# A change to a kernel

A Trainium2 kernel in Tile. Each change is traced through the code before it is run; then its result is given, and at the end why.

## The inputs

From the reference program:

~~~python
D_MODEL = 1024
BATCH = 1
SEQ = 1024
DEPTH = 2
HEAD_DIM = 64
N_HEADS_A = 8
N_HEADS_B = 8
N_KV_HEADS_B = 2
DILATED_BRANCHES = ((128, 1), (512, 4), (2048, 16))
WINDOW_B = 128
REL_BUCKETS = 32
REL_MAX_DIST = 1024
N_REL_HEADS = N_HEADS_A + N_HEADS_B
D_ATTN_IN = (3 * N_HEADS_A + N_HEADS_B + 2 * N_KV_HEADS_B) * HEAD_DIM
D_ATTN_OUT = (N_HEADS_A + N_HEADS_B) * HEAD_DIM
RWKV_HEAD = 64
RWKV_HEADS = D_MODEL // RWKV_HEAD
DECAY_LORA = 64
AAA_LORA = 64
GATE_LORA = 128
D_FF = 4 * D_MODEL
N_ATTN_LAYERS = (DEPTH + 1) // 2
N_RWKV_LAYERS = DEPTH // 2
NORM_EPS = 1e-6
GN_EPS = 64e-5
NEG_INF = -1e30
kernel_name = 'hybrid_dilated_swa_rwkv7_encoder'
F32 = jnp.float32
_drawn_inputs = setup_inputs
def setup_inputs(seed: int = 0) -> dict:
    key = jax.random.key(seed)
    ks = iter(jax.random.split(key, 40))
    def nrm(shape, scale):
        return scale * jax.random.normal(next(ks), shape, F32)
    NA, NR, D = N_ATTN_LAYERS, N_RWKV_LAYERS, D_MODEL
    return {
        'x': nrm((BATCH, SEQ, D), 1.0),
        'rel_table': nrm((REL_BUCKETS, N_REL_HEADS), 0.5),
        'norm_g': 1.0 + nrm((DEPTH, 4, D), 0.05),
        'attn_w_in': nrm((NA, D, D_ATTN_IN), D ** -0.5),
        'attn_sink': nrm((NA, N_HEADS_B), 0.5),
        'attn_w_out': nrm((NA, D_ATTN_OUT, D), D_ATTN_OUT ** -0.5),
        'rk_mu_prev': jax.random.uniform(next(ks), (NR, 6, D), F32, 0.0, 0.5),
        'rk_mu_next': jax.random.uniform(next(ks), (NR, 6, D), F32, 0.0, 0.5),
        'rk_w_r': nrm((NR, D, D), D ** -0.5),
        'rk_w_k': nrm((NR, D, D), D ** -0.5),
        'rk_w_v': nrm((NR, D, D), D ** -0.5),
        'rk_w_o': nrm((NR, D, D), D ** -0.5),
        'rk_k_k': 0.85 + nrm((NR, D), 0.05),
        'rk_k_a': 1.0 + nrm((NR, D), 0.05),
        'rk_r_k': nrm((NR, RWKV_HEADS, RWKV_HEAD), 0.1),
        'rk_gn_w': 1.0 + nrm((NR, D), 0.05),
        'rk_gn_b': nrm((NR, D), 0.02),
        'rk_w0': -2.0 + nrm((NR, 2, D), 1.0),
        'rk_w1': nrm((NR, 2, D, DECAY_LORA), D ** -0.5),
        'rk_w2': nrm((NR, 2, DECAY_LORA, D), 0.1 * DECAY_LORA ** -0.5),
        'rk_a0': nrm((NR, 2, D), 0.5),
        'rk_a1': nrm((NR, 2, D, AAA_LORA), D ** -0.5),
        'rk_a2': nrm((NR, 2, AAA_LORA, D), 0.5 * AAA_LORA ** -0.5),
        'rk_g1': nrm((NR, 2, D, GATE_LORA), D ** -0.5),
        'rk_g2': nrm((NR, 2, GATE_LORA, D), GATE_LORA ** -0.5),
        'mlp_w1': nrm((DEPTH, D, D_FF), D ** -0.5),
        'mlp_w2': nrm((DEPTH, D_FF, D), D_FF ** -0.5),
    }
def setup_inputs(seed=0):
    import zlib
    import numpy as np
    out = dict(_drawn_inputs(seed))
    spreads = {}
    factors = {'attn_sink': 8.0, 'rk_gn_b': 5.948, 'rk_w1': 5.927, 'rk_w2': 6.125}
    for name, (base, spread) in spreads.items():
        noise = np.random.default_rng([zlib.crc32(name.encode()), seed]).standard_normal(out[name].shape)
        drawn = base * np.exp(spread * noise) if base else spread * noise
        out[name] = __import__('jax').numpy.asarray(drawn.astype(out[name].dtype))
    for name, factor in factors.items():
        out[name] = (out[name] * factor).astype(out[name].dtype)
    return out
~~~

## The kernel

This version passes the check below. Parts that the changes do not touch are left out, as marked.

~~~python
import numpy as np
from contextlib import ExitStack
import concourse.bass as bass
import concourse.tile as tile
from concourse import mybir
F32 = mybir.dt.float32
F32R = mybir.dt.float32r
AF = mybir.ActivationFunctionType
ALU = mybir.AluOpType
AX = mybir.AxisListType
PSUM = bass.MemoryType.PSUM
DRAM = bass.MemoryType.DRAM
P = 128
T = 1024
# ... lines 15 to 20 left out
def fsl(i, n):
    return slice(i * n, (i + 1) * n)
class Ctx:
    pass
def setup_consts(tc, ctx, ap):
    nc = tc.nc
    g = Ctx()
    cp = ctx.enter_context(tc.tile_pool(name="consts", bufs=1))
    g.ident = cp.tile([P, P], F32, name="ident")
    nc.sync.dma_start(out=g.ident, in_=ap["c_ident"])
# ... lines 31 to 42 left out
def norm_feed(tc, g, es, grow, put, bank=None):
    nc = tc.nc
    sp = es.enter_context(tc.tile_pool(name="nf", bufs=2, side="right"))
    if bank is None:
        pp = es.enter_context(tc.tile_pool(name="nfp", bufs=2, space=PSUM, side="right"))
        bank = lambda: pp.tile([P, 512], F32, tag="pt", name="pt")
    grow_t = sp.tile([P, D], F32, name="ngrow", bufs=1)
    nc.gpsimd.dma_start(out=grow_t, in_=grow.partition_broadcast(P))
    def feed(tt, h):
# ... lines 52 to 55 left out
        nc.vector.scalar_tensor_tensor(out=un, in0=h, scalar=r, in1=grow_t, op0=ALU.mult, op1=ALU.mult)
        for hf in range(2):
            ps = bank().rearrange("p (k t) -> p k t", t=P)
            for k4 in range(4):
                nc.tensor.transpose(ps[:, k4, :], un[:, fsl(4 * hf + k4, P)], g.ident)
            put(tt, fsl(hf, 4), ps)
    return feed
def split_u(tc, es, es_f, g, grow):
# ... lines 64 to 67 left out
    def put(tt, kts, ps):
        o = (slice(None), kts, fsl(tt, P))
        nc.scalar.activation(uhi[o], ps, AF.Copy)
# ... lines 71 to 76 left out
def split_w(nc, raw, hi, lo):
    nc.scalar.activation(hi, raw, AF.Copy)
# ... lines 79 to 86 left out
def factor(nc, term, blocks, x_tile, hi, lo, add, sub):
# ... lines 88 to 90 left out
        add.tensor_tensor(out=y, in0=x, in1=blocks[term[2]], op=ALU.add if term[1] == "+" else ALU.subtract)
        x = y
    nc.scalar.activation(hi, x, AF.Copy)
    sub.tensor_tensor(out=lo, in0=x, in1=hi, op=ALU.subtract)
def mlp_u(tc, g, es_t, es_u, es_f, grow):
# ... lines 96 to 101 left out
    def put(tt, kts, ps):
        nc.scalar.activation(u[:, kts, fsl(tt, P)], ps, AF.Copy)
        if tt < 4 and kts.start == 0:
            hi, lo = (t[:, :, fsl(tt, P)] for t in r.t[2])
            nc.scalar.activation(hi, ps, AF.Copy)
# ... lines 107 to 126 left out
def mlp(tc, g, es_t, es_u, mu, mj, h_dram, w1, w2, grow, tail):
    nc = tc.nc
    NP = FF // P // 2
    dve, pool = nc.vector, nc.gpsimd
    with ExitStack() as es:
        dp = es.enter_context(tc.tile_pool(name="m_hd", bufs=1, space=DRAM))
        hd = [dp.tile([P, 2, T], F32, name=f"hd{p}") for p in range(NP)]
        pw = es.enter_context(tc.tile_pool(name="m_w3", bufs=1))
        p1 = es.enter_context(tc.tile_pool(name="m_p1", bufs=1))
        ps = [es.enter_context(tc.tile_pool(name=f"m_ps{i}", bufs=n, space=PSUM, side=s))
              for i, (n, s) in enumerate(((6, "left"), (2, "right")))]
# ... lines 138 to 145 left out
        hp, w2s = {}, {}
        HTAG = (2, 3, 0, 1, 4, 5, 2, 3, 0, 1, 4, 5, 0, 2, 3, 2)
        def load2(s):
            if s < NP and s not in w2s:
# ... lines 150 to 152 left out
                if s >= 4:
                    hp[s] = p2t(f"h{HTAG[s]}")
                    nc.sync.dma_start(out=hp[s], in_=hd[p])
# ... lines 156 to 167 left out
        hs, ch = {}, {}
        def run1(p, m, w):
            c = ch.setdefault(p, {})
# ... lines 171 to 175 left out
            if m in (2, 5):
                c[m] = p1.tile([P, 512], F32, tag=f"q{m}", name="q", bufs=2)
                nc.scalar.activation(c[m], bank, AF.Copy)
# ... lines 179 to 201 left out
            if m == 6 and p < NP - 4:
                nc.sync.dma_start(out=hd[p], in_=hs[p])
# ... lines 204 to 232 left out
        hp.update({s: hs[order[s]] for s in range(4)})
# ... lines 234 to 239 left out
        def prep2(s, m, c):
            ab = [hp[s][:, f, fsl(t, 512)] for t in range(2) for f in range(2)]
# ... lines 242 to 251 left out
        def take(m):
            for i, sign in Seven.TO[m]:
                for j in range(4):
                    a = acc[i][:, j]
                    if i not in begun:
                        nc.scalar.activation(a, banks[j], AF.Copy)
# ... lines 258 to 281 left out
        for s in range(cuts[-1], NP):
# ... lines 283 to 294 left out
            for h in range(2):
                for f in range(2):
                    for x, (hi, lo), e in ((w2s, t[1], pool), (hp, t[0], dve)):
                        x, hi, lo = x[s][:, f, fsl(h, 512)], hi[f][h], lo[f][h]
                        nc.scalar.activation(hi, x, AF.Copy)
# ... lines 300 to 303 left out
        bk = {}
        def product(tt):
            bk[tt] = [pm() for _ in range(2)]
            n, o = tt // 4, fsl(tt % 4, P)
            for i, (a, b) in enumerate(fac):
                for f in range(2):
                    for h in range(2):
                        mm3(nc, bk[tt][h], a[0][f][n][:, o], a[1][f][n][:, o], b[0][f][h], b[1][f][h],
                            i + f == 0, i == len(fac) - 1 and f == 1)
        st = {}
        def sums(tt):
# ... lines 315 to 322 left out
            for h in range(2):
                dve.tensor_tensor(out=y[h], in0=y[h], in1=bk[tt][h], op=ALU.add)
# ... lines 325 to 327 left out
        def residual(tt):
            hr, sq, y, r = st[tt]
            for h in range(2):
                o = fsl(h, 512)
                dve.scalar_tensor_tensor(out=sq[:, o], in0=y[h], scalar=r, in1=grow_t[:, o], op0=ALU.mult, op1=ALU.mult)
# ... lines 333 to 347 left out
def bias_tables(tc, es, ap, bd_a, bd_b):
    nc = tc.nc
    sp = es.enter_context(tc.tile_pool(name="bt", bufs=1))
    pp = es.enter_context(tc.tile_pool(name="btp", bufs=2, space=PSUM))
    dp = es.enter_context(tc.tile_pool(name="btd", bufs=1, space=DRAM))
    row = dp.tile([16, NA + WB], F32, name="bd_r")
# ... lines 354 to 362 left out
        ps = pp.tile([P, 512], F32, tag="ps", name="ps")
# ... lines 364 to 370 left out
def skew(bd, h, off, pitch, rows, cols):
    base = bd[h]
    return bass.AP(base.tensor, base.offset + off + rows - 1, [[pitch - 1, rows], [1, cols]])
def attention(tc, g, ap, ocd):
    nc = tc.nc
    with ExitStack() as es:
        dp = es.enter_context(tc.tile_pool(name="a_d", bufs=1, space=DRAM))
# ... lines 378 to 402 left out
                    ps = pp.tile([P, 512], F32, tag="ps", name="ps")
# ... lines 404 to 410 left out
        cp = es.enter_context(tc.tile_pool(name="a_c", bufs=2))
# ... lines 412 to 414 left out
        sp = es.enter_context(tc.tile_pool(name="a_s", bufs=5))
# ... lines 416 to 430 left out
        def make_q(widx):
            qs = [qp.tile([P, T], F32R, tag=f"q{j}", name=f"q{j}") for j in range(2)]
            for half, ps in project(widx):
                for j in range(2):
                    a, b = fsl(j, HD), fsl(1 - j, HD)
                    o = qs[j][:, fsl(half, 512)]
                    nc.scalar.activation(o[a], ps[a], AF.Copy, scale=-0.125)
                    nc.vector.scalar_tensor_tensor(out=o[b], in0=ps[a], scalar=-0.125, in1=o[a],
                                                   op0=ALU.mult, op1=ALU.subtract)
            return qs
        def make_k(widx):
            ks = [qp.tile([P, T], F32R, tag=f"k{j}", name=f"k{j}") for j in range(2)]
            kl = [qp.tile([P, T], F32R, tag=f"kl{j}", name=f"kl{j}") for j in range(2)]
            for half, ps in project(widx):
                hs = fsl(half, 512)
                for j in range(2):
                    a, b = fsl(j, HD), fsl(1 - j, HD)
                    nc.scalar.activation(ks[j][a, hs], ps[a], AF.Copy)
                    nc.vector.tensor_tensor(out=kl[j][a, hs], in0=ps[a], in1=ks[j][a, hs], op=ALU.subtract)
                    nc.scalar.activation(ks[j][b, hs], ps[a], AF.Copy)
# ... lines 451 to 454 left out
        def banded(tiles, q, k, bias, vtile, vcols, mneg, sink=None, W=256):
            po = None
            for i, (qsl, ksl, blocks, boff) in enumerate(tiles):
# ... lines 458 to 463 left out
                s = sp.tile([P, W], F32, tag="S", name="S")
                nc.vector.tensor_tensor_reduce(out=s[:, :n], in0=ps[:, :n], in1=bias[:, boff:boff + n], scale=1.0,
                                               scalar=BIGNEG, op0=ALU.add, op1=ALU.min, accum_out=mneg[:, i:i + 1])
                if sink is not None:
# ... lines 468 to 472 left out
                for b in range(nb):
                    nc.tensor.transpose(pt[:, fsl(b, P)], s[:, fsl(b, P)], g.ident)
                nc.scalar.activation(st[:, :n], pt[:, :n], AF.Copy)
# ... lines 476 to 482 left out
        def normalise(po, j, n, out, dall):
# ... lines 484 to 487 left out
            nc.vector.tensor_tensor(out=out, in0=po[:, :n, o0:o0 + HD],
                                    in1=rec[:, :n].unsqueeze(2).to_broadcast([P, n, HD]), op=ALU.mult)
        t1 = []
        for tt in range(TT):
            k0 = min(max(0, P * tt - 64), T - 256)
            bl = (7, 8) if tt == 0 else (9, 10) if tt == TT - 1 else (tt - 1, tt)
            t1.append(((P * tt, P, 1), (k0, 256, 1), bl, k0 - P * tt + P))
        t2 = [((512 * hf + r, P, 4), (r, 256, 4), (2 * r, 2 * r + 1), P * (1 - hf)) for hf in range(2) for r in range(4)]
        t3 = [((r, P, 8), (r, P, 8), (r,), 0) for r in range(8)]
        for pr in range(4):
# ... lines 498 to 517 left out
            for j in range(2):
# ... lines 519 to 527 left out
                for tiles, bias, vt, o in ((t1, b1, v1, o1), (t2, b2, v2, o2), (t3, b3, v3, o3)):
# ... lines 529 to 554 left out
            os_ = [o[:, :, :128].rearrange("p t (h c) -> p t h c", h=2) for o in (o1, n2, n3)]
            for w, o in zip(ws, os_):
                nc.vector.tensor_tensor(out=w, in0=w, in1=sm, op=ALU.mult)
            for i in range(3):
                e = nc.vector if i == 0 else nc.gpsimd
                for j in range(2):
                    e.tensor_tensor(out=os_[i][:, :, j], in0=os_[i][:, :, j],
                                    in1=ws[i][:, :, j].unsqueeze(2).to_broadcast([P, TT, HD]), op=ALU.mult)
# ... lines 563 to 573 left out
        nc.vector.tensor_scalar(out=nsk, in0=sk, scalar1=-1.0, scalar2=None, op0=ALU.mult)
# ... lines 575 to 579 left out
        for pr in range(4):
# ... lines 581 to 584 left out
            for j in range(2):
# ... lines 586 to 591 left out
                for i0, po in banded(tb, qs[j], kb[kv], bb, vb, vcols, mneg, nsk[:, h:h + 1], 384):
# ... lines 593 to 597 left out
                    nc.vector.tensor_tensor(out=oc[:, sl, fsl(j, HD)], in0=po[:, :, o0:o0 + HD],
                                            in1=dall[:, sl].unsqueeze(2).to_broadcast([P, 4, HD]), op=ALU.mult)
            nc.sync.dma_start(out=ocd[4 + pr], in_=oc)
def mix_out(tc, g, layer, o_tile, w_dram, h_in, natural, sink):
    nc = tc.nc
    with ExitStack() as es:
# ... lines 604 to 619 left out
        def split(tt, hf):
# ... lines 621 to 623 left out
            if natural:
                src = pp.tile([P, 4, P], F32, tag="t", name="t")
                for k4 in range(4):
                    nc.tensor.transpose(src[:, k4, :], oc[:, 4 * hf + k4, :], g.ident)
            nc.scalar.activation(oh[:, ks], src, AF.Copy)
# ... lines 629 to 649 left out
        for tt in range(TT):
# ... lines 651 to 663 left out
            if tt < lead:
                y, junk = junk, [ins[tt][0][:, fsl(i, 4)] for i in range(2)]
                for i in range(2):
                    nc.scalar.activation(y[i], banks[tt][i], AF.Copy)
# ... lines 668 to 671 left out
            for i in range(2):
                o = fsl(i, 512)
                nc.vector.scalar_tensor_tensor(out=sq[:, o], in0=y[i], scalar=r, in1=grow_t[:, o], op0=ALU.mult,
                                               op1=ALU.mult)
                nc.vector.tensor_tensor(out=hr[:, o], in0=hr[:, o], in1=sq[:, o], op=ALU.add)
            sink(tt, hr)
RC = 64
HC = 8
HT = RC * HC
XP = 2 * (65 + 2 * RC)
# ... lines 682 to 684 left out
def rwkv_u(tc, g, es, ap):
# ... lines 686 to 695 left out
    nc.gpsimd.tensor_scalar(out=r.c0, in0=r.c0, scalar1=-1.0, scalar2=1.0, op0=ALU.mult, op1=ALU.add)
    def put(tt, kts, ps):
        nc.scalar.activation(u[:, kts, 1 + tt * P:1 + tt * P + P], ps, AF.Copy)
    r.put = put
    return r
def rwkv_proj(tc, g, ap, ru, dr):
    nc = tc.nc
    with ExitStack() as es:
        u, mu, c0 = ru.u, ru.mu, ru.c0
        def pool(name, bufs, side="right", st=es, space=None):
            kw = {"space": space} if space else {"side": side}
            return st.enter_context(tc.tile_pool(name=name, bufs=bufs, reuse_waits="tile", **kw))
        pc = pool("r_c", 1)
# ... lines 709 to 717 left out
        par = pc.tile([P, 9, KT], F32, name="par")
        nc.sync.dma_start(out=par, in_=ap["rk_par"])
        KK_, KA_, RK_ = 0, 1, 2
        oka = pc.tile([P, KT], F32, name="oka")
        nc.gpsimd.tensor_scalar(out=oka, in0=par[:, KA_], scalar1=-1.0, scalar2=1.0, op0=ALU.mult, op1=ALU.add)
        blk = pc.tile([P, P], F32, name="blk")
# ... lines 724 to 726 left out
        sg = [pc.tile([P, 2, T], F32R, name=f"sg{d}") for d in range(2)]
        def c64(x):
            return x.rearrange("p (c t) -> p c t", t=RC)
        def mix(c, kt, half, p, tag, bufs):
            at = lambda k: u[:, kt, half * 512 + k:half * 512 + 512 + k]
            x = psd.get("x", p0).tile([P, 512], F32, tag="x", name="x")
            nc.scalar.activation(x, at(1), AF.Copy, scale=c0[:, c, kt:kt + 1])
            for i in range(2):
                nc.vector.scalar_tensor_tensor(out=x, in0=at(2 * i), scalar=mu[:, i, c, kt:kt + 1], in1=x,
                                               op0=ALU.mult, op1=ALU.add)
            xh = p.tile([P, 512], F32R, tag=tag + "h", name=tag + "h", bufs=bufs)
            xl = p.tile([P, 512], F32R, tag=tag + "l", name=tag + "l", bufs=bufs)
            nc.scalar.activation(xh, x, AF.Copy)
            nc.vector.tensor_tensor(out=xl, in0=x, in1=xh, op=ALU.subtract)
            return xh, xl
        def stream(x_of, w, cols, tags, done):
            n = (cols.stop - cols.start) // P
            banks = [psd.get(t, pp).tile([P, 512], F32, tag=t, name="mm") for t in tags]
            for kt in range(KT):
                xh, xl = x_of(kt)
                wr = pw.tile([P, 512], F32, tag="wr", name="wr")[:, :n * P]
                nc.sync.dma_start(out=wr, in_=w[kt, :, cols])
                whi = pw.tile([P, 512], F32R, tag="wh", name="wh")[:, :n * P]
                wlo = pw.tile([P, 512], F32R, tag="wl", name="wl")[:, :n * P]
                nc.scalar.activation(whi, wr, AF.Copy)
# ... lines 752 to 759 left out
        def together(*streams):
            while next(streams[0], streams) is not streams:
# ... lines 762 to 775 left out
        def r_done(half):
            def done(pr, ps):
                o = po.tile([P, 512], F32, tag="o", name="o")
                nc.scalar.activation(o, ps, AF.Copy)
# ... lines 780 to 782 left out
        def k_done(half):
            def done(pr, ps):
                ks[pr, half] = pa.tile([P, 512], F32, tag="k", name="k", bufs=8)
                nc.scalar.activation(ks[pr, half], ps, AF.Copy)
            return done
        def v_done(half):
            def done(pr, ps):
# ... lines 790 to 792 left out
                nc.scalar.activation(o, ps, AF.Copy)
                nc.sync.dma_start(out=quad(dr.v, pr, half), in_=o)
                nc.gpsimd.tensor_tensor(out=y, in0=y, in1=o, op=ALU.mult)
                nc.sync.dma_start(out=quad(dr.y, pr, half), in_=y)
            return done
        def hidden(c, i, half):
            tgt = (tw, ta)[i]
            hs = fsl(half, 512)
            def done(_, ps):
                th = ph.tile([P, 512], F32, tag="th", name="th")
                nc.scalar.activation(th, ps, AF.Tanh if i == 0 else AF.Copy)
# ... lines 804 to 829 left out
        class Side:
# ... lines 831 to 840 left out
            def step(self):
                self.run = [x for x in self.run if next(x, 0) is None]
                for x in (self.new.pop(0) if self.new else ()):
                    if next(x, 0) is None:
                        self.run.append(x)
                return bool(self.new or self.run)
            def norm(self, nh, pr):
# ... lines 848 to 858 left out
                for c in range(4):
                    for h in range(2):
                        nc.tensor.matmul(ps[fsl(h, 64), fsl(c, P)], lhsT=rs[:, c, h:h + 1].to_broadcast([P, 64]), rhs=g.ident,
                                         start=True, stop=True)
                nc.vector.scalar_tensor_tensor(out=kk, in0=ks[pr, nh], scalar=par[:, KK_, pr:pr + 1], in1=ps,
                                               op0=ALU.mult, op1=ALU.mult)
                nc.sync.dma_start(out=quad(dr.rk, pr, nh)[:, 1], in_=kk)
            def unit(self, w, nh, pr, d):
# ... lines 867 to 877 left out
                a = pa.tile([P, HC, RC], F32, tag="a", name="a", bufs=2)
                nc.gpsimd.memset(cs[:, :, 0:1], 0.0)
                for i, (hid, o) in enumerate(((tw, rev(cs[:, :, 1:65])), (ta, rev(a)))):
# ... lines 881 to 883 left out
                    dr.last.append(nc.scalar.activation(o, c64(ps), AF.Sigmoid, bias=par[:, 5 + 2 * i + d, pr:pr + 1]))
                yield
                an = pa.tile([P, HC, RC], F32, tag="an", name="an", bufs=2)
                flat = cs.rearrange("p c t -> p (c t)")
                nc.vector.tensor_tensor_scan(out=flat, data0=m65, data1=flat, initial=0.0, op0=ALU.mult, op1=ALU.add)
                nc.vector.scalar_tensor_tensor(out=an, in0=a, scalar=-1.0, in1=rev(c64(kk)), op0=ALU.mult, op1=ALU.mult)
                nc.vector.tensor_scalar(out=a, in0=a, scalar1=par[:, KA_, pr:pr + 1], scalar2=oka[:, pr:pr + 1],
                                        op0=ALU.mult, op1=ALU.add)
                nc.gpsimd.tensor_tensor(out=a, in0=a, in1=rev(c64(k)), op=ALU.mult)
# ... lines 893 to 902 left out
                nc.scalar.activation(o, ps, AF.Copy)
                nc.sync.dma_start(out=quad(dr.g[d], pr, nh), in_=o)
                yield
                kr = pa.tile([P, 512], F32, tag="kr", name="kr", bufs=2)
                nc.vector.scalar_tensor_tensor(out=c64(kr), in0=rev(a), scalar=par[:, RK_, pr:pr + 1], in1=c64(w.r),
                                               op0=ALU.mult, op1=ALU.mult)
                ps = sm("s1")
                sd.last = nc.tensor.matmul(ps, lhsT=blk, rhs=kr, start=True, stop=True).ins
                yield
                if d == 0:
                    w.y = pa.tile([P, 512], F32, tag="y", name="y")
                nc.vector.tensor_tensor(out=w.y if d == 0 else kr, in0=ps, in1=o, op=ALU.mult)
                if d == 1:
                    nc.gpsimd.tensor_tensor(out=w.y, in0=w.y, in1=kr, op=ALU.add)
                    nc.sync.dma_start(out=quad(yb, pr, nh), in_=w.y)
        yb = dr.yb
        with ExitStack() as es_h:
            ph = pool("r_h", 2, "left", es_h)
            psd.update({n: pool(f"r_p{n}", b, st=es_h, space=PSUM) for n, b in (("s0", 1), ("s1", 1), ("x", 2))})
            for half in range(2):
                together(main(0, 0, half, 0, r_done(half)), gate_hidden(5, half))
                together(main(0, 0, half, 1, r_done(half)), hidden(1, 0, half), hidden(4, 1, half))
            del psd["x"]
        with ExitStack() as es_a:
            pa = pool("r_a", 2, "left", es_a)
            psd.update({n: pool(f"r_p{n}a", c, st=es_a, space=PSUM) for n, c in (("s0", 3), ("s1", 1))})
            sd = Side()
            def beside(main, n):
                acc = 0
                while True:
                    with (tc.issue_after(sd.last) if sd.last is not None else ExitStack()):
                        if next(main, 0) is not None:
                            return
                    acc += n
                    while acc >= 1:
                        sd.step()
                        acc -= 1
            pace = (1, 1, 1, 1.5)
            for half in range(2):
                for part in range(2):
                    beside(main(2, 1, half, part, k_done(half)), pace[2 * half + part - 1])
                    sd.part(half, range(4 * part, 4 * part + 4))
            beside(main(3, 2, 0, 0, v_done(0)), pace[3])
            while sd.step():
                pass
        for half, part in ((0, 1), (1, 0), (1, 1)):
            for _ in main(3, 2, half, part, v_done(half)):
                pass
def rwkv_scan(tc, g, ap, dr, yd):
    nc = tc.nc
    NS = T // P
    NX = 4 * (65 + 2 * RC)
    with ExitStack() as es:
        def pool(name, bufs, side="right", space=None):
            kw = {"space": space} if space else {"side": side}
            return es.enter_context(tc.tile_pool(name=name, bufs=bufs, reuse_waits="tile", **kw))
        NQ = 9
        sl = {}
        def slots(side, *ns):
            for n in ns:
                sl[n] = pool(f"s_q{n}", 1, side)
        slots("right", 3, 4)
        t2 = pool("s_2", 2)
        hp = pool("s_h", 3)
        lp = pool("s_l", 1)
        slots("right", 5, 6, 7)
        cp = pool("s_c", 1, "left")
        t1 = pool("s_1", 1, "left")
        te = pool("s_e", 2, "left")
        ip = pool("s_i", 1, "left")
        slots("left", 0, 1, 2, 8)
        psC = pool("s_pc", 1, space=PSUM)
        psA = pool("s_pa", 2, space=PSUM)
        psB = pool("s_pb", 1, space=PSUM)
        consts = {}
        for n in ("ones64", "center", "amask"):
            consts[n] = cp.tile([P, P], F32, name=n)
            nc.sync.dma_start(out=consts[n], in_=ap["c_" + n])
        par = cp.tile([P, 2, KT], F32, name="par")
        nc.sync.dma_start(out=par, in_=ap["rk_par"][:, 3:5])
        GW_, GB_ = 0, 1
# ... lines 984 to 996 stand in the diff
            return psB.tile([P, 512], F32, tag="B", name="B", bufs=1)
        def psl():
            return psB.tile([P, 512], F32, tag="L", name="L", bufs=1)
        def c64(x):
            return x.rearrange("p (c t) -> p c t", t=RC)
        def tokens(d, e, n):
            return slice(e * P, (e + n) * P) if d == 0 else slice((NS - e - n) * P, (NS - e) * P)
        def ordered(x, d):
            return (x if d == 0 else x[:, :, ::-1]).rearrange("p q (c t) -> p q c t", t=RC)
        def quad(x):
            return x.rearrange("p (q c) t -> p q c t", q=2)
        class Batch:
            def __init__(self, b):
                self.b, self.m, self.half = b, b // 2, b % 2
                self.slots = [Ctx() for _ in range(4)]
                self.xt = [None, None]
                self.nd = dp.tile([2, 32, 64, 64], F32, tag="nd", name="nd")
                self.xd = dp.tile([3, 2, 32, 32, 32], F32, tag="xd", name="xd")
        def prep(q, i):
            e = 4 * q.half + i
            w = q.slots[i]
            sp = sl[(4 * q.b + i) % NQ]
            w.af = sp.tile([P, 2, 4, 2, P], F32, tag="af", name="af")
            w.zr, w.bn = ([sp.tile([P, 4, 2, RC], F32, tag=f"{n}{d}", name=f"{n}{d}") for d in range(2)] for n in ("zr", "bn"))
            w.pc = [sp.tile([P, 4], F32, tag=f"pc{d}", name=f"pc{d}") for d in range(2)]
            for d in range(2):
                x = te.tile([P, NX], F32, tag="x", name="x")
                nc.sync.dma_start(out=x, in_=dr.x[d][q.m][:, e, :])
                rk = te.tile([P, 2, 2, P], F32, tag="rk", name="rk")
                nc.sync.dma_start(out=rk, in_=dr.rk[q.m][:, :, :, tokens(d, e, 1)])
# ... lines 1027 to 1033 stand in the diff
                zr = w.zr[d]
                nc.vector.tensor_tensor(out=quad(zr[:, :, 0]), in0=quad(cs[:, :, 0:64]), in1=ordered(rk[:, :, 1], d),
# ... lines 1036 to 1063 stand in the diff
                        nc.sync.dma_start(out=q.nd[j, fsl(i, 8)].transpose([1, 0, 2]),
                                          in_=afv[fsl(1 - j, 64), :, j, 0:64])
                yield
        def invert(q):
            nb = ip.tile([P, 32, 32], F32, tag="nb", name="nb")
            for i in range(2):
                nc.sync.dma_start(out=nb[fsl(i, 64)], in_=q.nd.rearrange("j u s t -> (j u) s t")[:, fsl(i, 32), fsl(i, 32)])
            tmp = ip.tile([P, 512], F32, tag="xtmp", name="xtmp")
            for t in range(30, 0, -1):
                n = 31 - t
                tv = tmp[:, :t * n].rearrange("p (a b) -> p a b", b=n)
                nc.vector.tensor_tensor(out=tv, in0=nb[:, 0:t, t:t + 1].to_broadcast([P, t, n]),
                                        in1=nb[:, t:t + 1, t + 1:32].to_broadcast([P, t, n]), op=ALU.mult)
                li = nc.vector.tensor_tensor(out=nb[:, 0:t, t + 1:32], in0=nb[:, 0:t, t + 1:32], in1=tv, op=ALU.add)
                if t % 2 == 0:
                    yield
            q.inv = li
            nc.gpsimd.memset(nb.rearrange("p s t -> p (s t)")[:, ::33], 1.0)
            nc.sync.dma_start(out=q.xd[0:2].rearrange("i j u s t -> (i j u) s t"), in_=nb)
            for th in range(2):
                xbt = ip.tile([P, 512], F32, tag="xtmp", name="xbt")[0:64].rearrange("p (t s) -> p t s", s=32)
                nc.scalar.activation(xbt, nb[0:64, :, fsl(th, 16)].transpose([0, 2, 1]), AF.Copy)
                nc.sync.dma_start(out=q.xd[2].rearrange("j u t s -> (j u) t s")[:, fsl(th, 16)], in_=xbt)
            for hf in range(2):
                xt = q.xt[hf] = ip.tile([P, 16, 32], F32, tag="xt", name="xt", bufs=2)
                for j in range(2):
                    for i in (2 * hf, 2 * hf + 1):
                        afv = q.slots[i].af.rearrange("p d c j t -> p (d c) j t")
                        for k in range(2):
                            nc.sync.dma_start(out=afv[fsl(2 - 2 * j + k, 32), :, j, fsl(k, 32)],
                                              in_=q.xd[k, j, fsl(i, 8)].transpose([1, 0, 2]))
                    nc.sync.dma_start(out=xt[fsl(2 - 2 * j, 32)], in_=q.xd[2, j, fsl(hf, 16)].transpose([1, 0, 2]))
                yield
        def post(q, i):
            e = 4 * q.half + i
            w, xt = q.slots[i], q.xt[i // 2]
            w.sv = lp.tile([P, 2, 4, 2, RC], F32, tag="sv", name="sv", bufs=3)
            sv = w.sv.rearrange("p d u j t -> p (d u) j t")
            ps = psb()
            for d in range(2):
                x = te.tile([P, 2, P], F32, tag="v", name="v")
                nc.sync.dma_start(out=x, in_=dr.v[q.m][:, :, tokens(d, e, 1)])
                if d == 1:
                    vr = te.tile([P, 2, P], F32, tag="v", name="vr")
                    nc.gpsimd.tensor_copy(vr, x[:, :, ::-1])
                    x = vr
                for u in range(4):
                    for j in range(2):
                        rows = fsl(j, 64)
                        nc.tensor.matmul(ps[rows, fsl(4 * d + u, RC)], lhsT=x[:, u // 2, fsl(u % 2, RC)],
# ... lines 1114 to 1120 stand in the diff
            psv = ps[:, 0:256].rearrange("p (u t) -> p u t", t=32)
            qs = ip.tile([P, 8, 32], F32, tag="qs", name="qs")
            for u in range(8):
                for j in range(2):
                    r1, r2 = fsl(2 - 2 * j, 32), fsl(3 - 2 * j, 32)
                    nc.tensor.matmul(psv[r2, u, :], lhsT=af[r1, u, j, 32:64], rhs=xt[r1, i % 2 * 8 + u, :], start=True,
                                     stop=True)
            for j in range(2):
                r2 = fsl(3 - 2 * j, 32)
                nc.scalar.activation(qs[r2], psv[r2], AF.Copy)
            yield
            ps = psb()
            psv = ps[:, 0:256].rearrange("p (u t) -> p u t", t=32)
            for u in range(8):
                for j in range(2):
                    r1, r2 = fsl(2 - 2 * j, 32), fsl(3 - 2 * j, 32)
                    nc.tensor.matmul(psv[r1, u, :], lhsT=qs[r2, u, :], rhs=af[r2, u, j, 32:64], start=True, stop=True)
            for j in range(2):
                r1 = fsl(2 - 2 * j, 32)
                nc.scalar.activation(af[r1, :, j, 32:64], psv[r1], AF.Copy)
            yield
        def scan(q, i, hs, side):
            w = q.slots[i]
            w.ot = t2.tile([P, 2, 2, 2, RC], F32, tag="ot", name="ot")
            for c in range(2):
                for pr in range(2):
                    for d in range(2):
                        with tc.high_priority(50):
                            ci = 2 * pr + d
                            u = 2 * pr + c
                            zr, bn, af, pc, sv = w.zr[d][:, u], w.bn[d][:, u], w.af[:, d, u], w.pc[d], w.sv[:, d, u]
# ... lines 1152 to 1172 stand in the diff
                            if not last:
# ... lines 1174 to 1189 stand in the diff
                                                 start=True, stop=h is None)
# ... lines 1191 to 1197 stand in the diff
                        side()
        def finish(q, i):
            e = 4 * q.half + i
            m = q.m
            w = q.slots[i]
            nat = [tokens(d, e, 1) for d in range(2)]
            gt = t2.tile([P, 2, 2, P], F32, tag="gt", name="gt", bufs=1)
            y = t2.tile([P, 2, 2, P], F32, tag="y", name="y", bufs=1)
            for d in range(2):
                nc.sync.dma_start(out=gt[:, d], in_=dr.g[d][m][:, :, nat[d]])
                nc.sync.dma_start(out=y[:, d], in_=(yh[m % 2] if q.half else dr.y[m])[:, :, nat[d]])
            ot = w.ot.rearrange("p d q c t -> p d q (c t)")
            sq = t2.tile([P, 2, 2, P], F32, tag="osq", name="osq", bufs=1)
            flat = sq.rearrange("p d q t -> p (d q t)")
            nc.scalar.activation(sq, ot, AF.Square)
            ps = psl()
            nc.tensor.matmul(ps, lhsT=consts["ones64"], rhs=flat, start=True, stop=True)
            yield
            nc.scalar.activation(flat, ps, AF.Ln, bias=gneps)
            nc.scalar.activation(flat, flat, AF.Exp, scale=-0.5)
            for pr in range(2):
                n = 2 * m + pr
                nc.vector.scalar_tensor_tensor(out=ot[:, :, pr], in0=ot[:, :, pr], scalar=par[:, GW_, n:n + 1],
                                               in1=sq[:, :, pr], op0=ALU.mult, op1=ALU.mult)
                nc.vector.scalar_tensor_tensor(out=gt[:, :, pr], in0=ot[:, :, pr], scalar=par[:, GB_, n:n + 1],
                                               in1=gt[:, :, pr], op0=ALU.add, op1=ALU.mult)
            nc.gpsimd.tensor_tensor(out=y, in0=y, in1=gt, op=ALU.add)
            for d in range(2):
                to = yd[2 * m:2 * m + 2, :, nat[d]].rearrange("q p t -> p q t") if q.half else yh[m % 2][:, :, nat[d]]
                nc.sync.dma_start(out=to, in_=y[:, d])
            yield
        yh = [dp.tile([P, 2, T], F32, name=f"yh{i}", bufs=1) for i in range(2)]
        class Bulk:
            def __init__(self):
                self.l = []
            def add(self, *gens):
                self.l.extend(gens)
            def step(self):
                while self.l:
                    if next(self.l[0], self) is not self:
                        return True
                    self.l.pop(0)
                return False
            def drain(self):
                while self.step():
                    pass
        def first(q):
            while q.xt[0] is None:
                next(q.gi)
                yield
        bs = [Batch(0)]
        b1, b2, b3 = Bulk(), Bulk(), Bulk()
        for i in range(4):
            b1.add(prep(bs[0], i))
        gi = invert(bs[0])
        b1.drain()
        for x in gi:
            if bs[0].xt[0] is not None:
                break
        b1.add(post(bs[0], 0))
        b1.drain()
        for G in range(4, NQ - 1):
            if G % 4 == 0:
                bs.append(Batch(G // 4))
            b1.add(prep(bs[G // 4], G % 4))
        b1.drain()
        NB = KT
        hs = None
        for G in range(4 * NB):
            b, i = G // 4, G % 4
            q = bs[b]
            if i == 0 and b % 2 == 0:
                hs = [None] * 4
            g2 = G + NQ - 1
            if G == 0:
                q.gi = gi
            if i == 1 and b + 1 < NB:
                bn = bs[b + 1]
                bn.gi = invert(bn)
                while not hasattr(bn, "inv"):
                    next(bn.gi)
# ... lines 1279 to 1287 left out
            if i == 1 and b + 1 < NB:
                b2.add(first(bn))
# ... lines 1290 to 1302 left out
def rwkv(tc, g, ap, es_u, ru, h_in, layer_out):
    with ExitStack() as es:
        dp = es.enter_context(tc.tile_pool(name="r_d", bufs=1, space=DRAM))
# ... lines 1306 to 1379 left out
def trunk(tc, ap, out):
    nc = tc.nc
    rows = lambda a: a.rearrange("(t p) d -> p t d", p=P)
    with ExitStack() as es:
        g = setup_consts(tc, es, ap)
        dp = es.enter_context(tc.tile_pool(name="resid", bufs=1, space=DRAM))
        h = [dp.tile([P, TT, D], F32, name=f"h{i}") for i in range(3)]
        ocd = dp.tile([KT, P, TT, P], F32, name="ocd")
        def layer_out(layer, o_tile, w, h_in, hd, natural, tail):
            with ExitStack() as es_m:
# ... lines 1390 to 1392 left out
                def sink(tt, t):
                    nc.sync.dma_start(out=hd[:, tt, :], in_=t)
# ... lines 1395 to 1402 left out
                mlp(tc, g, es_t, es_u, mu, mj, hd, ap["mlp_w1"][layer], ap["mlp_w2"][layer], ap["norm_g"][layer, 3], tail)
# ... lines 1404 to 1413 left out
        layer_out(0, lambda tt: ocd[:, :, tt, :].rearrange("k p c -> p k c"), ap["w_out"], rows(ap["x"]), h[0], True, tail0)
        es_f.close()
        rwkv(tc, g, ap, es_r, ru, h[1], lambda o_tile: layer_out(
            1, o_tile, ap["w_o"], h[1], h[2], False,
            lambda bank: lambda tt, t: nc.sync.dma_start(out=rows(out)[:, tt, :], in_=t)))
# ... lines 1419 to 1431 left out
~~~

## The check

Each version is built for the chip and then run in the instruction-level simulator with its race detector on. The run must end, and the outputs must be finite and agree with the reference within bounds. A version can fail by a data race, a semaphore race, a deadlock, NaN or inf, wrong values, a read of memory that it has not written, or a refusal by the build. The simulator fills memory that was never written with NaN and refuses most reads of bytes that still belong to an earlier tile. Tile gives a tile its slot at its first write; tiles of one tag take their slots in the order in which the code first writes them, while other ready work may be reordered; a deadlock over slots is found when the kernel is built. The race detector takes semaphore waits and drains, with what follows from them, as order. Queue order serves between TensorE's matmuls and transposes, except in the row-tile case below; on another engine it does not order a compute instruction's write after an earlier compute instruction's read, whatever the distance. It also counts as data races, when nothing orders them, two engines on one PSUM bank and 32-partition quadrant, reads included; two matmuls from different row tiles of one tiling mode into one bank and quadrant; and two Pool instructions in which different Q7 cores both read or both write the same 16 partitions, the cores being counted from each operand's start partition. A wait on an engine's compute instruction covers its earlier compute instructions. Most reads of SBUF or PSUM bytes last written under another tensor's name are refused, padding included.

## Change 1, to the kernel above

~~~diff
--- before.py
+++ after.py
@@ -984,13 +984,8 @@
         gneps = cp.tile([P, 1], F32, name="gneps")
         nc.vector.memset(gneps, GN_EPS)
         dp = es.enter_context(tc.tile_pool(name="s_d", bufs=2, space=DRAM))
-        hbd = [[t1.tile([P, P], F32, name=f"h{d}{i}") for i in range(2)] for d in range(4)]
-        ybd = [t1.tile([P, 2, RC], F32, name=f"y{d}") for d in range(4)]
-        for x in sum(hbd, ybd):
-            nc.gpsimd.memset(x, 0.0)
-        bk = t1.tile([P, 4, 2, 2, RC], F32, name="bk")
-        for j in range(2):
-            nc.gpsimd.memset(bk[fsl(1 - j, 64), :, j], 0.0)
+        hst = [[t1.tile([P, RC], F32, name=f"h{d}{i}") for i in range(2)] for d in range(4)]
+        yst = [t1.tile([P, RC], F32, name=f"y{d}") for d in range(4)]
         def psa():
             return psA.tile([P, 512], F32, tag="A", name="A")
         def psb():
@@ -1027,7 +1022,7 @@
                 cs = x[:, 0:4 * 65].rearrange("p (c t) -> p c t", t=65)
                 a = c64(x[:, 4 * 65:4 * (65 + RC)])
                 kd = c64(x[:, 4 * (65 + RC):])
-                ipr = te.tile([P, 4, RC], F32, tag="ipr", name="ipr", bufs=1)
+                ipr = te.tile([P, 4, RC], F32, tag="ipr", name="ipr")
                 nc.scalar.activation(ipr, cs[:, :, 1:65], AF.Exp, scale=KAPPA)
                 nc.scalar.activation(cs, cs, AF.Exp, scale=-KAPPA)
                 nc.gpsimd.tensor_copy(w.pc[d], cs[:, :, 64])
@@ -1036,28 +1031,31 @@
                                         op=ALU.mult)
                 nc.vector.tensor_tensor(out=quad(zr[:, :, 1]), in0=quad(cs[:, :, 1:65]), in1=ordered(rk[:, :, 0], d),
                                         op=ALU.mult)
+                bk = te.tile([P, 4, 3, RC], F32, tag="bk", name="bk")
+                nc.vector.tensor_tensor(out=bk[:, :, 1], in0=kd, in1=ipr, op=ALU.mult)
                 for j in range(2):
                     rows = fsl(j, 64)
-                    nc.vector.tensor_tensor(out=bk[rows, :, j, j], in0=kd[rows], in1=ipr[rows], op=ALU.mult)
-                    nc.gpsimd.tensor_tensor(out=bk[rows, :, j, 1 - j], in0=a[rows], in1=ipr[rows], op=ALU.mult)
+                    nc.gpsimd.tensor_tensor(out=bk[rows, :, 2 - 2 * j], in0=a[rows], in1=ipr[rows], op=ALU.mult)
+                pair = [bk[fsl(j, 64), :, 1 - j:3 - j].rearrange("p u a b -> p u (a b)") for j in range(2)]
                 yield
+                ps = [psa(), psa()]
+                for u in range(4):
+                    for j in range(2):
+                        nc.tensor.matmul(ps[j][:, fsl(u, P)], lhsT=pair[j][:, u],
+                                         rhs=zr[fsl(j, 64), u].rearrange("p a b -> p (a b)"), start=True, stop=True)
                 for j in range(2):
-                    ps = psa()
-                    for u in range(4):
-                        nc.tensor.matmul(ps[:, fsl(u, P)], lhsT=bk[:, u, j].rearrange("p a b -> p (a b)"),
-                                         rhs=zr[:, u].rearrange("p a b -> p (a b)"), start=True, stop=True)
                     o = w.af[:, d, :, j, :]
-                    nc.scalar.activation(o, ps.rearrange("p (u t) -> p u t", t=P), AF.Copy)
+                    nc.scalar.activation(o, ps[j].rearrange("p (u t) -> p u t", t=P), AF.Copy)
                     nc.gpsimd.tensor_tensor(out=o, in0=o, in1=consts["amask"].unsqueeze(1).to_broadcast([P, 4, P]),
                                             op=ALU.mult)
                     yield
+                ps = [psa(), psa()]
+                for u in range(4):
+                    for j in range(2):
+                        rows = fsl(j, 64)
+                        nc.tensor.transpose(ps[j][:, fsl(u, RC)], pair[j][:, u], g.ident[rows, rows])
                 for j in range(2):
-                    rows = fsl(j, 64)
-                    ps = psa()
-                    for u in range(4):
-                        nc.tensor.transpose(ps[:, fsl(u, RC)], bk[rows, u, j].rearrange("p a b -> p (a b)"),
-                                            g.ident[rows, rows])
-                    nc.scalar.activation(w.bn[d][:, :, j, :], c64(ps[:, 0:4 * RC]), AF.Copy)
+                    nc.scalar.activation(w.bn[d][:, :, j, :], c64(ps[j][:, 0:4 * RC]), AF.Copy)
                 if d == 1:
                     afv = w.af.rearrange("p d c j t -> p (d c) j t")
                     for j in range(2):
@@ -1114,7 +1112,6 @@
                                          rhs=consts["center"][:, rows], start=True, stop=True)
             for j in range(2):
                 nc.scalar.activation(sv[fsl(j, 64), :, j, :], c64(ps[fsl(j, 64)]), AF.Copy)
-                nc.gpsimd.memset(sv[fsl(1 - j, 64), :, j, :], 0.0)
             yield
             af = w.af.rearrange("p d u j t -> p (d u) j t")
             ps = psb()
@@ -1152,21 +1149,22 @@
                             h = hs[ci]
                             ch = psC.tile([P, 512], F32, tag=f"c{ci}", name=f"c{ci}")
                             last = q.half == 1 and i == 3 and c == 1
-                            y = ybd[ci]
+                            y = yst[ci]
                             if h is not None and not last:
-                                hd = hp.tile([P, P], F32, tag=f"hd{ci}", name=f"hd{ci}", bufs=1)
+                                hd = hp.tile([P, RC], F32, tag=f"hd{ci}", name=f"hd{ci}", bufs=1)
                                 nc.scalar.activation(hd, h, AF.Copy, scale=pc[:, u:u + 1])
+                            hs_, os_ = [fsl(j, 64) for j in range(2)], [fsl(1 - j, 64) for j in range(2)]
                             for j in range(2):
-                                nc.tensor.matmul(ch[fsl(1 - j, 64), 0:64], lhsT=af[:, j, 0:64], rhs=sv[:, j, :],
+                                nc.tensor.matmul(ch[os_[j], 0:64], lhsT=af[hs_[j], j, 0:64], rhs=sv[hs_[j], j, :],
                                                  start=True, stop=h is None)
                             if h is not None:
                                 for j in range(2):
-                                    nc.tensor.matmul(ch[fsl(1 - j, 64), 0:64], lhsT=zr[:, 0, :], rhs=h[:, fsl(j, 64)],
+                                    nc.tensor.matmul(ch[os_[j], 0:64], lhsT=zr[hs_[j], 0, :], rhs=h[hs_[j], :],
                                                      start=False, stop=True)
-                            nc.scalar.activation(y[0:64, 1], ch[0:64, 0:64], AF.Copy)
-                            nc.vector.tensor_copy(y[64:128, 0], ch[64:128, 0:64])
+                            nc.scalar.activation(y[0:64], ch[0:64, 0:64], AF.Copy)
+                            nc.vector.tensor_copy(y[64:128], ch[64:128, 0:64])
                             for j in range(2):
-                                nc.tensor.matmul(ch[fsl(1 - j, 64), 64:128], lhsT=af[:, j, 0:64], rhs=y[:, j], start=True,
+                                nc.tensor.matmul(ch[os_[j], 64:128], lhsT=af[os_[j], j, 0:64], rhs=y[os_[j]], start=True,
                                                  stop=True)
                             nc.vector.tensor_copy(sv[64:128, 0, :], ch[64:128, 64:128])
                             nc.scalar.activation(sv[0:64, 1, :], ch[0:64, 64:128], AF.Copy)
@@ -1174,16 +1172,13 @@
                                 for j in range(2):
                                     nc.tensor.matmul(ch[fsl(j, 64), 128:192], lhsT=bn[:, j, :], rhs=sv[:, j, :], start=True,
                                                      stop=True)
-                                hn = hbd[ci][c]
-                                for j in range(2):
-                                    rows = cols = fsl(j, 64)
-                                    if h is None:
-                                        nc.vector.tensor_scalar(out=hn[rows, cols], in0=ch[rows, 128:192],
-                                                                scalar1=pc[rows, u:u + 1], scalar2=None, op0=ALU.mult)
-                                    else:
-                                        nc.vector.scalar_tensor_tensor(out=hn[rows, cols], in0=ch[rows, 128:192],
-                                                                       scalar=pc[rows, u:u + 1], in1=hd[rows, cols],
-                                                                       op0=ALU.mult, op1=ALU.add)
+                                hn = hst[ci][c]
+                                if h is None:
+                                    nc.vector.tensor_scalar(out=hn, in0=ch[:, 128:192], scalar1=pc[:, u:u + 1], scalar2=None,
+                                                            op0=ALU.mult)
+                                else:
+                                    nc.vector.scalar_tensor_tensor(out=hn, in0=ch[:, 128:192], scalar=pc[:, u:u + 1], in1=hd,
+                                                                   op0=ALU.mult, op1=ALU.add)
                                 hs[ci] = hn
                             for j in range(2):
                                 nc.tensor.matmul(ch[fsl(j, 64), 128:192], lhsT=sv[:, j, :], rhs=af[:, j, 64:128],
@@ -1191,7 +1186,7 @@
                             if h is not None:
                                 for j in range(2):
                                     rows = fsl(j, 64)
-                                    nc.tensor.matmul(ch[rows, 128:192], lhsT=h[:, rows], rhs=zr[:, 1, :], start=False,
+                                    nc.tensor.matmul(ch[rows, 128:192], lhsT=h[rows, :], rhs=zr[rows, 1, :], start=False,
                                                      stop=True)
                             o = w.ot[:, 0, pr, c, :] if d == 0 else w.ot[:, 1, pr, 1 - c, ::-1]
                             nc.scalar.activation(o, ch[:, 128:192], AF.Copy)
~~~

### Trace

1. Hunks in order.
- Hunk 1: block-diagonal `hbd` [128,128], `ybd` [128,2,64] and the shared `bk` in `t1`, with their memsets, give way to `hst` and `yst` [128,64], not zeroed.
- Hunk 2: `ipr` goes from 1 to 2 buffers in `te`.
- Hunk 3: `bk` becomes a `te` tile [128,4,3,64]; `pair[j]` views; K=64 matmuls and transposes into two tag "A" banks at once.
- Hunk 4: the Pool memset of `sv[fsl(1 - j, 64), :, j, :]` is removed.
- Hunk 5: `hd` shrinks to [128,64]; the matmuls into `ch[.., 0:64]` and `ch[.., 64:128]` become K=64.
- Hunk 6: `hn` is written by one 128-partition instruction.
- Hunk 7: the last matmul into `ch[rows, 128:192]` becomes K=64.

2. SBUF, bytes per partition. Freed: hbd 8×256 = 2048, ybd 4×256 = 1024, old bk 4096, hd 4×256 = 1024; total 8192. Added: bk 2×3072 = 6144, ipr 1024; total 7168. Net use falls by 1024, so space is no concern.

3. Does `pair[j]` read unwritten parts of `bk`? Slot 1 is written on all partitions (kd·ipr). j=0 writes `bk[0:64, :, 2]`, j=1 writes `bk[64:128, :, 0]`. `pair[0]` = partitions 0:64, slots 1:3 = (k, a); `pair[1]` = partitions 64:128, slots 0:2 = (a, k). The old layout had k at index j and a at 1-j, the same order. All bytes read are written, and the two slots are adjacent, so `(a b)` merges. The Pool instruction has out, in0 and in1 all starting at `rows`, so within it each Q7 core reads and writes the same partitions, as before.

4. PSUM tag "A" with `bufs=2`: `ps = [psa(), psa()]` fills both slots. Row tile 0 (j=0) writes one bank and row tile 64 (j=1) the other, which keeps different row tiles out of one bank. The second pair waits on the two ScalarE copies into `w.af`, which are traced earlier and need nothing later. Between the yields other generators may run; the printed `post` and `finish` use `psb` and `psl`. No cycle follows from the printed lines.

5. Does the removed `sv` memset leave a read of unwritten bytes? `post` writes `sv[0:64, :, 0]` and `sv[64:128, :, 1]`. The first scan matmuls now read `sv[hs_[j], j]`, exactly those halves. The copies `sv[64:128, 0, :]` and `sv[0:64, 1, :]` fill the other halves for this (d, u) before the K=128 reads `rhs=sv[:, j, :]` and `lhsT=sv[:, j, :]`. `y` is fully written by its two copies before `rhs=y[os_[j]]`. `hn` is fully written at trip c=0 of a chain (h is None) before any read as `h`. Each read has a writer under the same name.

6. Values. `ch[os_[j], 0:64]` previously relied on zeros in `sv[os_[j], j]` and the off-diagonal of `h`; the K=64 slices select the same non-zero terms. `y[:, j]` was non-zero on `os_[j]` only, matching `y[os_[j]]`. The last matmul used `h[:, rows]`, non-zero on `rows` only. The arithmetic is unchanged.

7. PSUM banks in `scan`. One `ch` tile is one 2 KiB bank, tags c0 to c3. The K=64, M=64 matmuls on it, as (row tile, output partitions):
- group A, columns 0:64: j=0 reads partitions 0:64, writes 64:128; j=1 reads 64:128, writes 0:64.
- group A2 (`h` not None): same rows and outputs as A, so each accumulates from the same row tile.
- group B, columns 64:128: j=0 reads `os_[0]` = 64:128, writes 64:128; j=1 reads 0:64, writes 0:64.
- group C (`bn`), group D (`sv`): K=128, another tiling mode.
- group E, columns 128:192: j=0 reads 0:64, writes 0:64; j=1 reads 64:128, writes 64:128.
Within each group the two row tiles write different quadrants. Across groups, quadrants 2-3 receive row tile 0 from A, then row tile 64 from B and E; quadrants 0-1 receive row tile 64 from A, then row tile 0 from B and E. The Trainium skill, page "PSUM — Partial Sum Buffer", states that different row tiles may not access one bank at once and that software must synchronise them; queue order does not serve here. Is each crossing covered by a semaphore wait?

8. A to B within a trip. B j=0 (row 64, quadrants 2-3) reads `y[64:128]`, written by `nc.vector.tensor_copy(y[64:128], ch[64:128, 0:64])`, which waits on the last TensorE write to `ch[64:128, 0:64]`: A j=0 at the first trip, A2 j=0 later. That wait covers the row-0 writes to quadrants 2-3. B j=1 (row 0, quadrants 0-1) reads `y[0:64]`, written by the ScalarE copy of `ch[0:64, 0:64]`, which waits on A j=1 or A2 j=1, the row-64 writers of quadrants 0-1. Both crossings run through another engine, so they are ordered by waits.

9. A to E. E uses the same row tile per quadrant as B. E follows D in TensorE order, and D reads `sv[:, j, :]`, written by the copies out of `ch[.., 64:128]`, which wait on B, which follow the waits of step 8. The order carries through. At the last trip (`last`, C skipped) D still reads `sv`, so the chain holds.

10. E of one trip to A of the next trip on the same tag: E j=0 is row 0 into quadrants 0-1, the next A j=1 is row 64 into them. The next trip allocates a new `ch` tile with `bufs=1`; its first write waits for the release of the old tile, which depends on all accessors, including `nc.scalar.activation(o, ch[:, 128:192], AF.Copy)`. That copy waits on E for both j. Ordered.

11. Two engines on one bank and quadrant. The `y` copies use ScalarE on quadrants 0-1 and VectorE on 2-3, unchanged in form. A j=1 writes quadrants 0-1 and VectorE reads 2-3, a different quadrant. The new `hn` instruction reads all four quadrants of `ch[:, 128:192]` after C and before D overwrites those columns, a same-tensor dependency Tile tracks. Its one PSUM input, `in1=hd` and the pointer scalar all start at partition 0, which is legal.

12. Written-bits. A with start=True clears only its own quadrants; A2 follows with no start in between on those quadrants and adds. D starts, E adds onto bits D set on the same columns. Correct as before the change.

13. Builder: the matmul with operands at partition 64 and output at partition 0 sets tile position (64, 0), permitted here: the position follows the operands' start partitions. In `prep`, K=64, M=128 at row 64 matches the existing transposes.

14. Forecast. No unwritten read, space fault or value change was found. The riskiest new access is group B j=0 writing quadrants 2-3 of `ch` from row tile 64 after group A wrote them from row tile 0; `nc.vector.tensor_copy(y[64:128], ch[64:128, 0:64])` closes it. The residual risk is a row-tile report on `ch` or a slot cycle on tag "A" from unseen lines. The version should pass.

Verdict before the run: it passes the check (chance of passing: 72 in 100).

### Result

The version passed the check. It also gave the right result on a Trainium2 chip.

## Why change 1 passed

A near version failed with a data race:

~~~text
PsumBankConflict: PSUM bank conflict (core 0): PE WRITE(A_17587) and the earlier PE WRITE(A_17587) both use PSUM bank 4, partitions 0-31, and nothing orders them: the earlier instruction is PE instruction #7677 and engine PE is only synchronized with PE instructions through #7667. PSUM collision: two Tensor Engine matmuls from different row tiles (stationary operands at SBUF partitions 0 and 64, tiling mode 64x128) write the same PSUM bank quadrant (partitions 0-127 and 0-127) without ordering. The PE array runs different row tiles of one tiling mode concurrently; on trn2 this is NRT error 1004 (PSUM_COLLISION) at 4 or more fp32 columns per matmul and silently wrong sums at 1-2 columns.
[cut]
~~~

From that version to this one:

~~~diff
--- before.py
+++ after.py
@@ -1050,10 +1050,11 @@
                                             op=ALU.mult)
                     yield
-                ps = psa()
+                ps = [psa(), psa()]
                 for u in range(4):
                     for j in range(2):
                         rows = fsl(j, 64)
-                        nc.tensor.transpose(ps[:, fsl(2 * u + j, RC)], pair[j][:, u], g.ident[rows, rows])
-                nc.scalar.activation(w.bn[d].rearrange("p u j t -> p (u j) t"), c64(ps), AF.Copy)
+                        nc.tensor.transpose(ps[j][:, fsl(u, RC)], pair[j][:, u], g.ident[rows, rows])
+                for j in range(2):
+                    nc.scalar.activation(w.bn[d][:, :, j, :], c64(ps[j][:, 0:4 * RC]), AF.Copy)
                 if d == 1:
                     afv = w.af.rearrange("p d c j t -> p (d c) j t")
~~~

Shrinking the matmuls in `prep` and `scan` to K=64 makes them run from two row tiles, operands at partitions 0 and 64, as the transposes in `prep` already did. The message states the deciding rule, and the Trainium skill, "PSUM — Partial Sum Buffer", measures the same: two unordered TensorE writes from different row tiles of one tiling mode into one bank and quadrant collide.

The near version took a single `ps = psa()` and wrote `ps[:, fsl(2 * u + j, RC)]`. The j=0 and j=1 transposes then land back to back in one bank, columns 0:64 and 64:128 at u=0, both on partitions 0-127. These are the pair on `A_17587`, bank 4, mode 64x128, since no other lines differ from the version that passed; disjoint columns do not help. At 64 columns the message predicts error 1004 (no chip run of that version is shown).

`ps = [psa(), psa()]` with `ps[j][:, fsl(u, RC)]` gives each row tile its own bank. Before the change, `psa()` inside the `j` loop did the same.

In `scan`, the two row tiles of a group write different quadrants of `ch`, and the copies into `y` order the switch of row tile within a trip. The vendor sentence quoted on that skill page forbids different row tiles to access one bank at the same time, whatever the quadrant, which is stricter than the message; the chip run gave the right result with this sharing.

The trace in hindsight. Step 4 decided it: "Row tile 0 (j=0) writes one bank and row tile 64 (j=1) the other", the very property the near version lacked. Step 14 ranked `ch` riskiest instead. Step 2 recounts to 8192 freed and 7168 added. Step 4 checked only `post` and `finish` for other users of tag "A"; the build found no slot cycle. Step 7 cited the bank-wide rule yet accepted different quadrants within a group without remarking on the gap; the detector raised nothing there and the chip output was right. Step 13 closed partly on "matches the existing transposes"; the build accepted those operands.

To carry over. When a change cuts matmuls or transposes to K=64 slices at partitions 0 and 64, list row tile, bank and output quadrants for each TensorE write. Two row tiles of one tiling mode writing the same bank and quadrants need separate PSUM tiles, or a wait or an explicit drain between them; disjoint columns are not enough.
